# A change to a kernel

A Trainium2 kernel in Tile for eight cores. Each change is traced through the code before it is run; then its result is given, and at the end why.

## The inputs

From the reference program:

~~~python
D_MODEL = 1024
BATCH = 1
SEQ = 1024
DEPTH = 2
D_PLE = 256
N_MIXERS = 2
GDN_HEADS = 8
GDN_DK = 128
GDN_DV = 128
GDN_CONV = 4
GDN_CHUNK = 64
GDN_QK = GDN_HEADS * GDN_DK
GDN_V = GDN_HEADS * GDN_DV
GDN_IN = 2 * GDN_QK + 2 * GDN_V + 2 * GDN_HEADS
FOX_HEADS = 16
FOX_DH = 64
FOX_BLOCK = 128
FOX_W = FOX_HEADS * FOX_DH
FOX_IN = 4 * FOX_W + FOX_HEADS
N_GDN = (DEPTH + 1) // 2
N_FOX = DEPTH // 2
DN_ALPHA = (2 * DEPTH) ** 0.25
DN_BETA = (8 * DEPTH) ** -0.25
LN_EPS = 1e-5
RMS_EPS = 1e-6
kernel_name = 'hybrid_gdn_fox_deepnorm_ple'
F32 = jnp.float32
_drawn_inputs = setup_float32
def setup_float32(seed: int = 0) -> dict:
    key = jax.random.key(0)
    ks = jax.random.split(key, 20)
    nrm = jax.random.normal
    x = nrm(ks[0], (BATCH, SEQ, D_MODEL), F32)
    p = nrm(ks[1], (DEPTH, BATCH, SEQ, D_PLE), F32)
    ln_g = 1.0 + 0.02 * nrm(ks[2], (DEPTH, D_MODEL), F32)
    ln_b = 0.02 * nrm(ks[3], (DEPTH, D_MODEL), F32)
    ple_w_gate = nrm(ks[4], (DEPTH, D_MODEL, D_MODEL), F32) * D_MODEL ** -0.5
    ple_w_proj = nrm(ks[5], (DEPTH, D_PLE, D_MODEL), F32) * D_PLE ** -0.5
    gdn_w_in = nrm(ks[6], (N_GDN, D_MODEL, GDN_IN), F32) * D_MODEL ** -0.5
    gdn_conv_w = nrm(ks[7], (N_GDN, GDN_CONV, 2 * GDN_QK + GDN_V), F32) * GDN_CONV ** -0.5
    gdn_a_log = jnp.log(jax.random.uniform(ks[8], (N_GDN, GDN_HEADS), F32, 1.0, 16.0))
    dt = jnp.exp(jax.random.uniform(ks[9], (N_GDN, GDN_HEADS), F32, np.log(1e-3), np.log(1e-1)))
    gdn_dt_bias = dt + jnp.log(-jnp.expm1(-dt))
    gdn_norm_g = 1.0 + 0.02 * nrm(ks[10], (N_GDN, GDN_DV), F32)
    gdn_w_out = nrm(ks[11], (N_GDN, GDN_V, D_MODEL), F32) * (GDN_V ** -0.5) * DN_BETA
    fox_w_in = nrm(ks[12], (N_FOX, D_MODEL, FOX_IN), F32) * D_MODEL ** -0.5
    fox_b_f = jax.random.uniform(ks[13], (N_FOX, FOX_HEADS), F32, 1.0, 5.0)
    fox_q_norm_g = 1.0 + 0.02 * nrm(ks[14], (N_FOX, FOX_DH), F32)
    fox_k_norm_g = 1.0 + 0.02 * nrm(ks[15], (N_FOX, FOX_DH), F32)
    fox_w_out = nrm(ks[16], (N_FOX, FOX_W, D_MODEL), F32) * (FOX_W ** -0.5) * DN_BETA
    return {'x': x, 'p': p, 'ln_g': ln_g, 'ln_b': ln_b, 'ple_w_gate': ple_w_gate,
            'ple_w_proj': ple_w_proj, 'gdn_w_in': gdn_w_in, 'gdn_conv_w': gdn_conv_w,
            'gdn_a_log': gdn_a_log, 'gdn_dt_bias': gdn_dt_bias, 'gdn_norm_g': gdn_norm_g,
            'gdn_w_out': gdn_w_out, 'fox_w_in': fox_w_in, 'fox_b_f': fox_b_f,
            'fox_q_norm_g': fox_q_norm_g, 'fox_k_norm_g': fox_k_norm_g, 'fox_w_out': fox_w_out}
def setup_float32(seed=0):
    import zlib
    import numpy as np
    out = dict(_drawn_inputs(seed))
    spreads = {}
    factors = {'gdn_norm_g': 8.0, 'fox_q_norm_g': 8.0, 'fox_k_norm_g': 8.0}
    for name, (base, spread) in spreads.items():
        noise = np.random.default_rng([zlib.crc32(name.encode()), seed]).standard_normal(out[name].shape)
        drawn = base * np.exp(spread * noise) if base else spread * noise
        out[name] = __import__('jax').numpy.asarray(drawn.astype(out[name].dtype))
    for name, factor in factors.items():
        out[name] = (out[name] * factor).astype(out[name].dtype)
    return out
def setup_inputs():
    return {k: jnp.asarray(v).astype(jnp.bfloat16) for k, v in setup_float32(0).items()}
~~~

## The kernel

This version passes the check below. Parts that the changes do not touch are left out, as marked.

~~~python
import numpy as np
import ml_dtypes
from concourse import mybir
import concourse.bass as bass
from concourse.replica_groups import get_cc_xor_peer_info
BF = mybir.dt.bfloat16
F32 = mybir.dt.float32
AF = mybir.ActivationFunctionType
OP = mybir.AluOpType
AX = mybir.AxisListType
ALPHA = 4.0 ** 0.25
BIG = 1e30
GROUPS = [list(range(8))]
STAGE = 99
def input_shard_spec():
    return {}
def _odd(m, s, par):
    return m.reshape(128, 128 // (2 * s), 2, s)[:, :, par, :].reshape(128, 64)
def _consts():
    p = np.arange(128)
    r, c = p[:, None], p[None, :]
    full = [np.eye(128),
# ... lines 23 to 39 left out
    cb = np.concatenate(full, 1).astype(ml_dtypes.bfloat16)
# ... lines 41 to 46 left out
def kernel(tc, ins, outs):
    nc = tc.nc
    V, A, P, T, SY = nc.vector, nc.scalar, nc.gpsimd, nc.tensor, nc.sync
# ... lines 50 to 58 left out
    NCB = cb_np.shape[1] // 128
    x = ins["x"][0]
    gw = ins["gdn_w_in"][0]
    def bcl(ap, n=128):
        return ap.unsqueeze(2).broadcast_to([ap.shape[0], ap.shape[1], n])
    def bcm(ap, n):
        return ap.unsqueeze(1).broadcast_to([128, n, 128])
    with tc.sbuf_pool(name="main", bufs=1) as mp:
        cb = mp.tile([128, NCB, 128], BF, name="cb")
        ch = mp.tile([128, 8, 64], BF, name="ch")
        cf = mp.tile([128, 2, 128], F32, name="cf")
        ident = cb[:, 0, :]
        triu, ones = cf[:, 0, :], cf[:, 1, :]
        xown = mp.tile([128, 1024], BF, name="xown")
        oT = mp.tile([128, 8, 128], BF, name="oT")
        oR = mp.tile([128, 8, 128], BF, name="oR")
        wout = mp.tile([128, 8, 1024], BF, name="wout")
        wgate = mp.tile([128, 8, 1024], BF, name="wgate")
        fwqk = mp.tile([128, 8, 2064], BF, name="fwqk")
        lng = mp.tile([128, 2, 1024], BF, name="lng")
        lnb = mp.tile([128, 2, 1024], BF, name="lnb")
        gbb = mp.tile([128, 32], BF, name="gbb")
        uwc = mp.tile([128, 8, 2], BF, name="uwc")
        uwr = mp.tile([2, 1024], BF, name="uwr")
        gbr = mp.tile([32, 128], BF, name="gbr")
        gbc = mp.tile([128, 32], F32, name="gbc")
        ppj = mp.tile([128, 2, 1024], BF, name="ppj")
        fwv = mp.tile([128, 8, 1024], BF, name="fwv")
        pown = mp.tile([128, 2, 256], BF, name="pown")
        pT = mp.tile([128, 4, 128], BF, name="pT")
        x2 = mp.tile([128, 1024], BF, name="x2")
        x2T = mp.tile([128, 8, 128], BF, name="x2T")
        mhalf = mp.tile([128, 16], F32, name="mhalf")
        P.memset(mhalf[:], -0.5)
        mtmp = mp.tile([128, 1], F32, name="mtmp")
        epst = mp.tile([128, 2], F32, name="epst")
        P.memset(epst[:, 0:1], 1e-6)
        P.memset(epst[:, 1:2], 1e-5)
        def rsqa(dst, src, e, scale=1.0):
            s_i = A.activation(dst, src, AF.Sqrt, scale=scale, bias=epst[:, e:e + 1])
            V.reciprocal(dst, dst)
            return s_i
        rsv = []
        def rsq(dst, src, eps, scale=1.0):
            n = src.shape[1]
            rsv.append(V.tensor_scalar(out=dst, in0=src, scalar1=scale, scalar2=eps, op0=OP.mult, op1=OP.add))
            return P.tensor_tensor(out=dst, in0=dst, in1=mhalf[:, 0:n], op=OP.pow)
        def ln_rows(l, pst, after):
            gv = gbb[:].rearrange("p (l a k) -> p l a k", l=2, a=2)
            up = pst([128, 8, 2], F32)
            for m in range(8):
                for k in range(8):
                    T.matmul(up[:, m, :], lhsT=wgate[:, k, m * 128:(m + 1) * 128], rhs=gv[:, l, :, k], start=k == 0, stop=k == 7)
            with tc.issue_after(after.ins):
                V.tensor_copy(uwc[:], up[:])
        def ln_rows2(pst):
            ut = pst([2, 8, 128], BF)
            for m in range(8):
                T.transpose(ut[:, m, :], uwc[:, m, :], ident)
            V.tensor_copy(uwr[:], ut[:].rearrange("p m c -> p (m c)"))
        with tc.sbuf_pool(name="gdn", bufs=1) as gp, tc.psum_pool(name="psA", bufs=2) as pa:
            def PA(tag, shape, dt=F32):
                return pa.tile(shape, dt, tag=tag, name="pa_" + tag, bufs=2)
            xn = wout
            xT = gp.tile([128, 8, 1024], BF, name="xT")
            wz = gp.tile([128, 8, 128], BF, name="wz")
            wba = gp.tile([128, 8, 16], BF, name="wba")
            wba2 = gp.tile([128, 8, 2], BF, name="wba2")
            wqkv = gp.tile([128, 3, 8, 128], BF, name="wqkv")
            cwr = gp.tile([12, 128], BF, name="cwr")
            sel = gp.tile([24, 8, 128], BF, name="sel")
            alog = gp.tile([128, 1], BF, name="alog")
            dtb = gp.tile([128, 1], BF, name="dtb")
            ngc = gp.tile([128, 1], BF, name="ngc")
            ngf = gp.tile([128, 1], F32, name="ngf")
            wz0 = gp.tile([128, 256], BF, name="wz0")
            wproj = gp.tile([128, 4, 1024], BF, name="wproj")
            V.memset(wz0[:], 0.0)
            gwv = gw.rearrange("(k p) c -> p k c", p=128)
            def ldw(g):
                SY.dma_start(out=wqkv[:, g], in_=gwv[:, :, bass.ds(pid * 128 + g * 1024, 128)])
            def ldx(b):
                SY.dma_start(out=xn[:, b, :], in_=x[b * 128:(b + 1) * 128, :])
# ... lines 142 to 174 left out
            dg = gp.tile([128, 12, 128], BF, name="dg")
            cwT = gp.tile([128, 12], F32, name="cwT")
            hT = gp.tile([128, 3, 1028], BF, name="hT")
            for g in range(3):
                V.memset(hT[:, g, 0:3], 0.0)
            qkv = [gp.tile([128, 8, 128], BF, name=n) for n in ("qs", "ks", "vs")]
            ba = gp.tile([128, 8, 2], F32, name="ba")
            A.activation(mtmp[:], mhalf[:, 0:1], AF.Exp)
            def warm0(n, tag):
                w_ = PA(tag, [128, 256])
                for _ in range(n):
                    T.matmul(w_[:], lhsT=wz0[:, 0:128], rhs=wz0[:], start=True, stop=True)
            Rt = gp.tile([128, 8, 128], BF, name="Rt")
            Tt = gp.tile([128, 8, 128], BF, name="Tt")
            Xs = [gp.tile([128, 8, 128], BF, name=f"Xs{i}") for i in range(5)]
            def xpose(b):
                tp = PA(("x", "r")[b % 2], [128, 8, 128], BF)
                for k in range(8):
                    t_i = T.transpose(tp[:, k, :], xn[:, b, k * 128:(k + 1) * 128], ident)
                if b % 2 == 0:
                    V.tensor_copy(xT[:, :, b * 128:(b + 1) * 128], tp[:])
                else:
                    A.copy(xT[:, :, b * 128:(b + 1) * 128], tp[:])
                return t_i
            def proj_in(g, b0, nb, tag="pj", after=None):
                n = nb * 128
                hp = PA(tag, [128, n])
# ... lines 202 to 211 left out
            DT = gp.tile([128, 8, 128], F32, name="DT")
# ... lines 213 to 258 left out
            yy = gp.tile([128, 8, 2], F32, name="yy")
            ay = gp.tile([128, 8, 2], F32, name="ay")
            nea = gp.tile([128, 1], F32, name="nea")
            go = gp.tile([128, 8], F32, name="go")
            lbt = gp.tile([128, 8], F32, name="lbt")
            bo = gp.tile([128, 8], F32, name="bo")
            Gc = gp.tile([128, 8], F32, name="Gc")
            nGc = gp.tile([128, 8], F32, name="nGc")
            Gb = gp.tile([128, 8], F32, name="Gb")
            eG = gp.tile([128, 8, 2], F32, name="eG")
            eGd = gp.tile([128, 8], F32, name="eGd")
            beG = gp.tile([128, 8], F32, name="beG")
            glast = gp.tile([128, 8], F32, name="glast")
            Gs = gp.tile([128, 3, 8], BF, name="Gs")
            Gr = gp.tile([128, 8], F32, name="Gr")
            G24 = gp.tile([24, 128], BF, name="G24")
            DN = gp.tile([128, 8, 128], F32, name="DN")
            dgl = gp.tile([128, 8, 128], BF, name="dgl")
# ... lines 277 to 325 left out
            ss = gp.tile([128, 2, 8], F32, name="ss")
            kT = gp.tile([128, 8, 128], BF, name="kT")
            qT = gp.tile([128, 8, 128], BF, name="qT")
            kda = gp.tile([128, 8, 2, 128], BF, name="kda")
            vkb = gp.tile([128, 8, 2, 128], BF, name="vkb")
            Lb = gp.tile([128, 8, 128], BF, name="Lb")
            X6 = gp.tile([128, 8, 64], BF, name="X6")
            uw = hT[:].rearrange("p g t -> p (g t)")[:, 0:2048].rearrange("p (c a n) -> p c a n", a=2, n=128)
            AQ = wqkv[:, 0:2].rearrange("p a k n -> p (a k n)").rearrange("p (c a n) -> p c a n", a=2, n=128)
            sq2 = gp.tile([128, 2, 128], BF, name="sq2")
            szg = gp.tile([128, 8, 128], BF, name="szg")
            V.tensor_copy(ngf[:], ngc[:])
            pk = []
            def sumsq(h):
                c0 = h * 4
                cs = slice(c0, c0 + 4)
                for b in range(4):
                    V.tensor_tensor_reduce(out=Lb[:, c0 + b, :], in0=qkv[1][:, c0 + b, :], in1=qkv[1][:, c0 + b, :], scale=1.0, scalar=0.0,
                                           op0=OP.mult, op1=OP.add, accum_out=ss[:, 1, c0 + b:c0 + b + 1])
                pk.append(rsq(ss[:, 1, cs], ss[:, 1, cs], 4e-6))
# ... lines 346 to 360 left out
            def prep_q(h):
# ... lines 362 to 376 left out
                with tc.issue_after(pk[1].ins):
                    P.tensor_tensor(out=vkb[:, cs, 1, :], in0=k_, in1=bcl(beG[:, cs]), op=OP.mult)
                    P.tensor_tensor(out=vkb[:, cs, 0, :], in0=v_, in1=bcl(bo[:, cs]), op=OP.mult)
                    P.tensor_tensor(out=kda[:, cs, 0, :], in0=k_, in1=bcl(eGd[:, cs]), op=OP.mult)
            def par(ap, s, q):
                return ap.rearrange("p (n two s) -> p n two s", two=2, s=s)[:, :, q, :]
            def par2(t, cs, s, q):
                return t[:, cs, :].rearrange("p c (n two s) -> p c n two s", two=2, s=s)[:, :, :, q, :]
            def c4(ap, s):
                return ap.rearrange("p c (n s) -> p c n s", s=s)
            def bch(lev, s):
                return ch[:, lev, :].rearrange("p (n s) -> p n s", s=s).unsqueeze(1).broadcast_to([128, 4, 64 // s, s])
            def invert(g, lev):
# ... lines 390 to 402 left out
                if lev < 6:
                    X = Xs[lev - 1]
# ... lines 405 to 423 left out
            def mats(g):
                c0 = g * 2
                cs = slice(c0, c0 + 2)
                zp = PA("x", [128, 2, 256])
                for b in range(2):
                    T.matmul(zp[:, b, :], lhsT=Rt[:, c0 + b, :], rhs=vkb[:, c0 + b].rearrange("p a b -> p (a b)"), start=True, stop=True)
                A.copy(uw[:, cs].rearrange("p c a b -> p c (a b)"), zp[:])
                ap_ = PA("r", [128, 2, 2, 128])
                for b in range(2):
                    T.matmul(ap_[:, b, :, :], lhsT=uw[:, c0 + b, 1, :], rhs=kda[:, c0 + b, :, :], start=True, stop=False)
                    T.matmul(ap_[:, b, 1, :], lhsT=qkv[0][:, c0 + b, :], rhs=dgl[:, c0 + b, :], start=False, stop=True)
                V.tensor_copy(AQ[:, cs].rearrange("p c a b -> p (c a b)"), ap_[:].rearrange("p c a b -> p (c a b)"))
            Sb = [gp.tile([128, 128], BF, name=f"Sb{i}") for i in range(8)]
            oss = gp.tile([128, 8], F32, name="oss")
            ob = gp.tile([128, 8, 128], BF, name="ob")
            osq = gp.tile([128, 2, 128], BF, name="osq")
            def chain(c):
                sp = PA("t", [128, 128])
                T.matmul(sp[:], lhsT=kda[:, c, 0, :], rhs=uw[:, c, 0, :], start=True, stop=c == 0)
                if c > 0:
                    T.matmul(sp[:], lhsT=AQ[:, c, 0, :], rhs=Sb[c][:], start=False, stop=True)
                if c == 0:
                    V.tensor_copy(Sb[1][:], sp[:])
                else:
                    V.scalar_tensor_tensor(out=Sb[c + 1][:], in0=Sb[c][:], scalar=eG[:, c, 0:1], in1=sp[:], op0=OP.mult, op1=OP.add)
            def outs1(cl, tag):
                n = len(cl)
                op_ = PA(tag, [128, n, 128])
                for b, c in enumerate(cl):
                    T.matmul(op_[:, b, :], lhsT=kda[:, c, 1, :], rhs=uw[:, c, 0, :], start=True, stop=c == 0)
                    if c > 0:
                        mm = T.matmul(op_[:, b, :], lhsT=AQ[:, c, 1, :], rhs=Sb[c][:], start=False, stop=True)
                cs = slice(cl[0], cl[0] + n)
                for b, c in enumerate(cl):
                    a_i = A.activation(osq[:, b, :], op_[:, b, :], AF.Square, accum_out=oss[:, c:c + 1])
                p_i = rsq(oss[:, cs], oss[:, cs], 1e-6, 1.0 / 128)
                return cl, op_, mm, a_i, p_i, rsv[-1]
            def outs2(st_, tag2, after):
                cl, op_ = st_[:2]
                n = len(cl)
                cs = slice(cl[0], cl[0] + n)
                for b, c in enumerate(cl):
                    with tc.issue_after(after[b].ins):
                        V.scalar_tensor_tensor(out=ob[:, c, :], in0=op_[:, b, :], scalar=oss[:, c:c + 1], in1=szg[:, c, :], op0=OP.mult, op1=OP.mult)
                tp = PA(tag2, [128, n, 128], BF)
                for b, c in enumerate(cl):
                    t_i = T.transpose(tp[:, b, :], ob[:, c, :], ident)
                return t_i, V.tensor_scalar(out=oT[:, cs, :], in0=tp[:], scalar1=ngf[:], scalar2=None, op0=OP.mult)
# ... lines 472 to 555 left out
        def tail(l, xres, xo, wp, PT, done, pieces):
            xp = wp.tile([128, 1024], BF, name="xp")
            st = wp.tile([128, 2, 6], F32, name="st")
            mv = wp.tile([128, 2], F32, name="mv")
            ve = wp.tile([128, 1], F32, name="ve")
            rs = wp.tile([128, 1], F32, name="rs")
            hrs = wp.tile([128, 1], F32, name="hrs")
            ms = wp.tile([128, 2], BF, name="ms")
            msT = wp.tile([2, 128], BF, name="msT")
            nn = wp.tile([128, 1024], BF, name="nn")
            th = wp.tile([128, 1024], BF, name="th")
            xT_ = wp.tile([128, 8, 128], BF, name="xT_")
# ... lines 568 to 598 left out
            for q in range(pieces):
# ... lines 600 to 603 left out
                T.matmul(gpz[:], lhsT=msT[:], rhs=uwr[:, qs], start=False, stop=True)
                A.activation(th[:, qs], gpz[:], AF.Tanh, scale=hrs[:])
                V.tensor_tensor(out=th[:, qs], in0=th[:, qs], in1=ppj[:, l, qs], op=OP.mult)
                V.tensor_tensor(out=xo[:, qs], in0=nn[:, qs], in1=th[:, qs], op=OP.add)
                done(q)
            return rs_i
        with tc.sbuf_pool(name="fox", bufs=1, reuse_waits="tile") as fp:
            fwz = fp.tile([128, 8, 1024], BF, name="fwz")
            bfb = fp.tile([128, 16], BF, name="bfb")
            gc = fp.tile([128, 2], BF, name="gc")
            gcol = fp.tile([128, 1], F32, name="gcol")
            QK = fp.tile([128, 2, 8, 2, 128], BF, name="QK")
            with tc.psum_pool(name="psB", bufs=2) as pb:
                def PB(tag, shape, dt=F32):
                    return pb.tile(shape, dt, tag=tag, name="pb_" + tag, bufs={"pj": 6, "tp": 2}[tag])
                with tc.sbuf_pool(name="t0", bufs=1, reuse_waits="tile") as wp:
                    V.tensor_copy(fwz[:, :, 0:1], oR[:, :, 0:1])
                    for k in range(8):
                        SY.dma_start(out=fwz[:, k, :], in_=fwd[:, k, 3072:4096])
                    def to_x2T(hf):
                        tp = PB("tp", [128, 4, 128], BF)
                        for k in range(4):
                            T.transpose(tp[:, k, :], x2[:, hf * 512 + k * 128:hf * 512 + (k + 1) * 128], ident)
                        V.tensor_copy(x2T[:, hf * 4:hf * 4 + 4, :], tp[:])
                    rs_i = tail(0, xown, x2, wp, PB, to_x2T, 2)
                P_after = tc.issue_after(rs_i.ins)
                with P_after:
                    P.memset(QK[64:128], 0.0)
                SY.dma_start(out=bfb[:], in_=ins["fox_b_f"][0].partition_broadcast(128))
                for hh in range(2):
# ... lines 634 to 636 left out
                for h in range(2):
                    SY.dma_start(out=QK[64:68, h, :, 0, :], in_=qr_d[:, h * 1024:(h + 1) * 1024].rearrange("a (b c) -> a b c", c=128))
                lfsnd = fp.tile([128, 8, 6], BF, name="lfsnd")
                lfr = fp.tile([128, 8, 6], BF, name="lfr")
                vs_ = fp.tile([128, 8, 130], BF, name="vsend")
                vr = fp.tile([128, 8, 130], BF, name="vrecv")
                zsnd = fp.tile([128, 8, 128], BF, name="zsnd")
                zr = fp.tile([128, 8, 128], BF, name="zr")
                qkT = fp.tile([128, 8, 2, 128], BF, name="qkT")
                with tc.issue_after(rs_i.ins):
                    P.memset(vs_[:], 2.0)
                plast = [None]
                def proj(w, c0, n):
                    p_ = PB("pj", [128, n])
                    for k in range(8):
                        plast[0] = T.matmul(p_[:], lhsT=x2T[:, k, :], rhs=w[:, k, c0:c0 + n], start=k == 0, stop=k == 7)
                    return p_
                fy = fp.tile([128, 16], F32, name="fy")
                fa = fp.tile([128, 16], F32, name="fa")
                lfs = fp.tile([128, 8, 2], F32, name="lfs")
                fss = fp.tile([128, 2, 16], F32, name="fss")
                fsq = fp.tile([128, 2, 16, 64], BF, name="fsq")
                fn = fp.tile([128, 2, 16, 64], BF, name="fn")
                lf = fp.tile([128, 2, 8], F32, name="lf")
                pre = fp.tile([128, 2, 8], F32, name="pre")
                nch = fp.tile([128, 16], F32, name="nch")
                auxk = fp.tile([128, 16, 68], BF, name="auxk")
                auxq = fp.tile([128, 16, 68], BF, name="auxq")
                with tc.issue_after(rs_i.ins):
                    P.memset(pre[:], 0.0)
                    for a_ in (auxk, auxq):
                        P.memset(a_[:], 0.0)
                    P.memset(auxk[:, :, 64:65], 1.0)
                    aq_i = P.memset(auxq[:, :, 65:68], 1.0)
                og = fp.tile([128, 8, 1024], BF, name="og")
                with tc.issue_after(aq_i.ins):
                    for r_ in range(1, 8):
                        P.memset(og[:, r_, :], 0.0)
                zt = fp.tile([128, 2, 512], F32, name="zt")
                def zgate(hf, p_):
                    A.activation(zt[:, hf, :], p_[:], AF.Tanh, scale=0.5)
                    V.scalar_tensor_tensor(out=zsnd[:, hf * 4:hf * 4 + 4, :].rearrange("p a b -> p (a b)"), in0=zt[:, hf, :], scalar=1.0,
                                           in1=p_[:], op0=OP.add, op1=OP.mult)
                def qk_proj(qk, after):
                    for hf in range(2):
                        hs = slice(hf * 8, hf * 8 + 8)
                        p_ = proj(fwqk, qk * 1024 + hf * 512, 512)
                        p3 = p_[:].rearrange("p (h d) -> p h d", d=64)
                        with tc.issue_after(fln_i.ins):
                            A.activation(fsq[:, qk, hs, :], p3, AF.Square)
                        with tc.issue_after(after.ins):
                            V.tensor_reduce(out=fss[:, qk, hs], in_=fsq[:, qk, hs, :], axis=AX.X, op=OP.add)
                        s_i = rsqa(fss[:, qk, hs], fss[:, qk, hs], 0, 1.0 / 64)
                        fi = V.tensor_tensor(out=fn[:, qk, hs, :], in0=p3, in1=bcl(fss[:, qk, hs], 64), op=OP.mult)
                        tp = PB("tp", [128, 4, 128], BF)
                        for j in range(4):
                            T.transpose(tp[:, j, :], fn[:, qk, hf * 8 + 2 * j:hf * 8 + 2 * j + 2, :].rearrange("p a b -> p (a b)"), ident)
                        if qk == 0:
                            c_i = A.activation(qkT[:, hf * 4:hf * 4 + 4, qk, :], tp[:], AF.Identity, scale=gcol[:])
                        else:
                            c_i = A.copy(qkT[:, hf * 4:hf * 4 + 4, qk, :], tp[:])
                    return fi, s_i, c_i
                with tc.collective(replica_groups=GROUPS, shared_outs=[lfr[:], QK[0:64], vr[:]], sems=3) as cc:
                    r0, r1, r2 = cc.sems
                    fps = proj(fwqk, 2048, 16)
                    V.tensor_tensor(out=fy[:], in0=fps[:], in1=bfb[:], op=OP.add)
                    A.activation(fa[:], fy[:], AF.Abs)
                    A.activation(fa[:], fa[:], AF.Exp, scale=-1.0)
                    fln_i = A.activation(fa[:], fa[:], AF.Ln, bias=1.0)
                    V.scalar_tensor_tensor(out=lfs[:].rearrange("p a b -> p (a b)"), in0=fy[:], scalar=0.0, in1=fa[:], op0=OP.min, op1=OP.subtract)
                    for i in range(3):
                        lf_i = V.tensor_copy(lfsnd[:, :, 2 * i:2 * i + 2], lfs[:])
                        if i < 2:
                            V.tensor_tensor(out=lfs[:], in0=lfs[:], in1=lfsnd[:, :, 2 * i:2 * i + 2], op=OP.subtract)
                    i0 = cc.remote_dma_broadcast_einops(lfr[:], lfsnd[:], remote_sem=r0, rearrange="R P S F -> S P R F")
                    cc.wait_inc(r0, i0, acquire=[lfr[:]])
                    qk_proj(0, lf_i)
                    fn_i, s_i, c_i = qk_proj(1, lf_i)
                    with tc.issue_after(s_i.ins):
                        A.activation(mtmp[:], mhalf[:, 0:1], AF.Exp)
                    for hf in range(2):
                        p_ = proj(fwv, hf * 512, 512)
                        v_i = plast[0]
                        p4 = p_[:].rearrange("p (j a d) -> p j a d", a=2, d=64)
                        with tc.issue_after(c_i.ins):
                            A.copy(vs_[:].rearrange("p j (a d) -> p j a d", a=2)[:, hf * 4:hf * 4 + 4, :, 0:64], p4)
                    i1 = 0
                    for h in range(2):
                        i1 += cc.remote_dma_broadcast_einops(QK[0:64, h].rearrange("p b q t -> p b (q t)"), qkT[h * 64:h * 64 + 64].rearrange("p b q t -> p b (q t)"), remote_sem=r1, rearrange="R P S F -> S P R F")
                    cc.wait_inc(r1, i1, acquire=[QK[0:64]])
                    lfv = lf[:].rearrange("p h b -> p b h")
                    with tc.issue_after(fn_i.ins):
                        V.tensor_tensor(out=lfv, in0=lfr[:, :, 4:6], in1=lfr[:, :, 2:4], op=OP.add)
                    V.tensor_tensor(out=lfv, in0=lfv, in1=lfr[:, :, 0:2], op=OP.add)
                    for h in range(2):
                        V.tensor_tensor_scan(out=pre[:, h, 1:8], data0=ones[:, 0:7], data1=lf[:, h, 0:7], initial=0.0, op0=OP.mult, op1=OP.add)
                    cps = PB("tp", [128, 16])
                    with tc.issue_after(v_i.ins):
                        T.matmul(cps[:], lhsT=triu, rhs=lf[:].rearrange("p h b -> p (h b)"), start=True, stop=False)
                    cps_i = T.matmul(cps[:], lhsT=ones, rhs=pre[:].rearrange("p h b -> p (h b)"), start=False, stop=True)
                    V.tensor_scalar(out=nch[:], in0=cps[:], scalar1=-1.0, scalar2=None, op0=OP.mult)
                    for i in range(3):
                        ax_i = V.tensor_copy(auxk[:, :, 65 + i], nch[:])
                        if i < 2:
                            V.tensor_tensor(out=nch[:], in0=nch[:], in1=auxk[:, :, 65 + i], op=OP.subtract)
                    zp0 = PB("pj", [128, 512])
                    with tc.issue_after(cps_i.ins):
                        for k in range(4):
                            z_i = T.matmul(zp0[:], lhsT=x2T[:, k, :], rhs=fwz[:, k, 0:512], start=k == 0, stop=False)
                    for h in range(2):
                        tp = PB("tp", [68, 8, 128], BF)
                        for b in range(8):
                            with tc.issue_after(z_i.ins):
                                aux_i = T.transpose(tp[:, b, :], auxk[:, h * 8 + b, :], ident)
                        if h:
                            A.copy(QK[64:68, h, :, 1, :], tp[64:68, :, :])
                        else:
                            cc_i = V.tensor_copy(QK[64:68, h, :, 1, :], tp[64:68, :, :])
                    with tc.issue_after(aux_i.ins):
                        for k in range(4, 8):
                            zz_i = T.matmul(zp0[:], lhsT=x2T[:, k, :], rhs=fwz[:, k, 0:512], start=False, stop=k == 7)
                    with tc.issue_after(cc_i.ins):
                        zgate(0, zp0)
                    i2 = cc.remote_dma_broadcast_einops(vr[:], vs_[:], remote_sem=r2, rearrange="R P S F -> S P R F")
                    cc.wait_inc(r2, i2, acquire=[vr[:]])
            for k in range(8):
                SY.dma_start(out=wgate[:, k, :], in_=ins["ple_w_gate"][1][k * 128:(k + 1) * 128, :])
            ob1 = fp.tile([128, 8, 128], BF, name="ob1")
            ob2 = fp.tile([128, 8, 128], BF, name="ob2")
            units = [[(0, 7)], [(1, 7)], [(0, 0), (0, 6)], [(1, 0), (1, 6)], [(0, 1), (0, 5)], [(1, 1), (1, 5)],
                     [(0, 2), (0, 4)], [(1, 2), (1, 4)], [(0, 3), (1, 3)]]
            with tc.sbuf_pool(name="att", bufs=6) as ap, tc.psum_pool(name="psC", bufs=1, reuse_waits="tile") as pc:
                def PC(tag, shape, bufs, dt=F32):
                    return pc.tile(shape, dt, tag=tag, name="pc_" + tag, bufs=bufs)
                def pass1(u):
                    sp = PC("s1", [128, 8, 128], 2)
                    i0 = 0
                    for h, tb in units[u]:
                        for g0 in range(i0 // 4, (i0 + tb) // 4 + 1):
                            a, b = max(i0, g0 * 4), min(i0 + tb + 1, g0 * 4 + 4)
                            last = b == i0 + tb + 1
                            T.matmul(sp[:, a:b, :], lhsT=QK[:, h, tb, 0, :], rhs=QK[:, h, a - i0:b - i0, 1, :], start=True, stop=not last)
                            if last:
                                m_i = T.matmul(sp[:, b - 1, :], lhsT=ident, rhs=cb[:, 3, :], start=False, stop=True)
                        i0 += tb + 1
                    i0 = 0
                    for h, tb in units[u]:
                        r_i = V.tensor_reduce(out=auxq[:, h * 8 + tb, 64:65], in_=sp[:, i0:i0 + tb + 1, :].rearrange("p a b -> p (a b)"), axis=AX.X, op=OP.max, negate=True)
                        i0 += tb + 1
                    m = len(units[u])
                    tq = PC("tq", [68, 2, 128], 1, BF)
                    for i, (h, tb) in enumerate(units[u]):
                        T.transpose(tq[:, i, :], auxq[:, h * 8 + tb, :], ident)
                    (h0, t0), (h1, t1) = units[u][0], units[u][-1]
                    if m == 1:
                        dst = QK[64:68, h0, t0:t0 + 1, 0, :]
                    elif h0 == h1:
                        dst = QK[64:68, h0, t0:t1 + 1:t1 - t0, 0, :]
                    else:
                        dst = QK[64:68, 0:2, t0, 0, :]
                    A.copy(dst, tq[64:68, 0:m, :])
                    return m_i, r_i
                def pass2(u):
                    flat = [(i, h, tb, sb) for i, (h, tb) in enumerate(units[u]) for sb in range(tb + 1)]
                    po = PC("po", [128, 2, 65], 1)
                    pts = []
                    for bk in range(2):
                        sp = PC("s2", [128, 4, 128], 2)
                        for j, (i, h, tb, sb) in enumerate(flat[bk * 4:bk * 4 + 4]):
                            T.matmul(sp[:, j, :], lhsT=QK[:, h, sb, 1, :], rhs=QK[:, h, tb, 0, :], start=True, stop=sb != tb)
                            if sb == tb:
                                T.matmul(sp[:, j, :], lhsT=ident, rhs=cb[:, 1, :], start=False, stop=True)
                        pt = ap.tile([128, 4, 128], BF, name="pt")
                        A.activation(pt[:], sp[:], AF.Exp)
                        pts.append(pt)
                    for n, (i, h, tb, sb) in enumerate(flat):
                        T.matmul(po[:, i, :], lhsT=pts[n // 4][:, n % 4, :], rhs=vr[:, sb, h * 65:h * 65 + 65], start=sb == 0, stop=sb == tb)
                    m = len(units[u])
                    rl = ap.tile([128, 2], F32, name="rl")
                    last = V.reciprocal(rl[:, 0:m].unsqueeze(2), po[:, 0:m, 64:65])
                    for i, (h, tb) in enumerate(units[u]):
                        if u == 8 or (i == 0 and u > 3):
                            last = V.scalar_tensor_tensor(out=ob2[:, tb, h * 64:h * 64 + 64], in0=po[:, i, 0:64], scalar=rl[:, i:i + 1],
                                                          in1=zr[:, tb, h * 64:h * 64 + 64], op0=OP.mult, op1=OP.mult)
                            continue
                        A.activation(ob1[:, tb, h * 64:h * 64 + 64], po[:, i, 0:64], AF.Identity, scale=rl[:, i:i + 1])
                        P.tensor_tensor(out=ob2[:, tb, h * 64:h * 64 + 64], in0=ob1[:, tb, h * 64:h * 64 + 64], in1=zr[:, tb, h * 64:h * 64 + 64], op=OP.mult)
                    return last
                def to_oT(tbs):
                    tp = PC("s1", [128, 8, 128], 2, BF)
                    for tb in tbs:
                        T.transpose(tp[:, tb, :], ob2[:, tb, :], ident)
                    for a, b in ((0, 3), (4, 8)) if len(tbs) > 1 else ((3, 4),):
                        (V.tensor_copy if a == 3 else A.copy)(oT[:, a:b, :], tp[:, a:b, :])
                U = len(units)
                for s in range(U + 3):
                    last = pass2(s - 3) if s > 3 else None
                    if s == U + 1:
                        to_oT([0, 1, 2, 4, 5, 6, 7])
                    if s < U:
                        if last is None or s == 3:
                            p_i = pass1(s)
                        else:
                            with tc.issue_after(last.ins):
                                pass1(s)
                    if s == 0:
                        zp1 = PC("po", [128, 512], 1)
                    if 1 <= s <= 3:
                        for k in ((0, 1, 2), (3, 4), (5, 6, 7))[s - 1]:
                            with tc.issue_after(p_i[0].ins):
                                T.matmul(zp1[:], lhsT=x2T[:, k, :], rhs=fwz[:, k, 512:1024], start=k == 0, stop=k == 7)
                    if s == 2:
                        p2_i = p_i
                    if s == 3:
                        with tc.issue_after(p2_i[1].ins):
                            zgate(1, zp1)
                        with tc.collective(replica_groups=GROUPS, shared_outs=[zr[:]], sems=1) as cc:
                            (r3,) = cc.sems
                            i3 = cc.remote_dma_broadcast_einops(zr[:], zsnd[:], remote_sem=r3, rearrange="R P S F -> S P R F")
                            cc.wait_inc(r3, i3, acquire=[zr[:]])
                        last = pass2(0)
                        P.tensor_copy(wout[:, :, 0:1], zr[:, :, 0:1])
                        for k in range(8):
                            SY.dma_start(out=wout[:, k, :], in_=ins["fox_w_out"][0][k * 128:(k + 1) * 128, :])
                to_oT([3])
            with tc.collective(replica_groups=GROUPS, shared_outs=[oR[:]], sems=1) as cc:
                (r,) = cc.sems
                inc = cc.remote_dma_broadcast_einops(oR[:], oT[:], remote_sem=r, rearrange="R P S F -> S P R F")
                cc.wait_inc(r, inc, acquire=[oR[:]])
            with tc.sbuf_pool(name="fin", bufs=1, reuse_waits="tile") as wp, tc.psum_pool(name="psD", bufs=2, reuse_waits="tile") as pd:
                def PD(tag, shape, dt=F32):
                    return pd.tile(shape, dt, tag=tag, name="pd_" + tag, bufs={"pj": 4, "tp": 2}[tag])
                x3 = wp.tile([128, 1024], BF, name="x3")
                ln_rows(1, lambda sh, dt: PD("pj", sh, dt), last)
                ln_rows2(lambda sh, dt: PD("pj", sh, dt))
                wd = PD("pj", [128, 512])
                for _ in range(2):
                    T.matmul(wd[:], lhsT=ident, rhs=lng[:, 0, 0:512], start=True, stop=True)
                tail(1, x2, x3, wp, PD, lambda q: None, 4)
                hs = [slice(q * 256, (q + 1) * 256) for q in range(4)]
                with tc.collective(replica_groups=GROUPS, shared_outs=[og[:]], sems=4) as cc:
                    for arm in tc.SwitchCoreId([mybir.EngineType.Pool], n=128):
                        r = arm.logical % 8
                        if r:
                            to = get_cc_xor_peer_info(arm.logical, r)
                            for hf in range(4):
                                cc.remote_dma(og[:, r, hs[hf]], x3[:, hs[hf]], remote_sem=cc.sems[hf], pid=to.peer_pid,
                                              routing_id=to.peer_routing_id, dma_engine_mask=to.peer_dma_mask)
                        else:
                            cc.wait_entry_barrier(synchronizes=[og[:]])
                            inc = sum(bin(get_cc_xor_peer_info(arm.logical + q, q).peer_dma_mask).count("1") for q in range(1, 8))
# ... lines 888 to 893 left out
~~~

## The check

Each version is built for the chip and then run in the instruction-level simulator with its race detector on. The run must end, and the outputs must be finite and agree with the reference within bounds. A version can fail by a data race, a semaphore race, a deadlock, NaN or inf, wrong values, a read of memory that it has not written, or a refusal by the build. The simulator fills memory that was never written with NaN and refuses most reads of bytes that still belong to an earlier tile. Tile gives a tile its slot at its first write; tiles of one tag take their slots in the order in which the code first writes them, while other ready work may be reordered; a deadlock over slots is found when the kernel is built.

## Change 1, to the kernel above

~~~diff
--- before.py
+++ after.py
@@ -673,10 +673,12 @@
                     for r_ in range(1, 8):
                         P.memset(og[:, r_, :], 0.0)
                 zt = fp.tile([128, 2, 512], F32, name="zt")
-                def zgate(hf, p_):
-                    A.activation(zt[:, hf, :], p_[:], AF.Tanh, scale=0.5)
-                    V.scalar_tensor_tensor(out=zsnd[:, hf * 4:hf * 4 + 4, :].rearrange("p a b -> p (a b)"), in0=zt[:, hf, :], scalar=1.0,
-                                           in1=p_[:], op0=OP.add, op1=OP.mult)
+                zc = fp.tile([128, 2, 512], F32, name="zc")
+                def zgate(hf, p_, sq):
+                    sq(lambda: A.activation(zt[:, hf, :], p_[:], AF.Tanh, scale=0.5))
+                    sq(lambda: A.copy(zc[:, hf, :], p_[:]))
+                    P.tensor_tensor(out=zt[:, hf, :], in0=zt[:, hf, :], in1=zc[:, hf, :], op=OP.mult)
+                    P.tensor_tensor(out=zsnd[:, hf * 4:hf * 4 + 4, :].rearrange("p a b -> p (a b)"), in0=zt[:, hf, :], in1=zc[:, hf, :], op=OP.add)
                 def qk_proj(qk, after):
                     for hf in range(2):
                         hs = slice(hf * 8, hf * 8 + 8)
@@ -755,8 +757,7 @@
                     with tc.issue_after(aux_i.ins):
                         for k in range(4, 8):
                             zz_i = T.matmul(zp0[:], lhsT=x2T[:, k, :], rhs=fwz[:, k, 0:512], start=False, stop=k == 7)
-                    with tc.issue_after(cc_i.ins):
-                        zgate(0, zp0)
+                    zgate(0, zp0, lambda f: f())
                     i2 = cc.remote_dma_broadcast_einops(vr[:], vs_[:], remote_sem=r2, rearrange="R P S F -> S P R F")
                     cc.wait_inc(r2, i2, acquire=[vr[:]])
             for k in range(8):
@@ -768,25 +769,37 @@
             with tc.sbuf_pool(name="att", bufs=6) as ap, tc.psum_pool(name="psC", bufs=1, reuse_waits="tile") as pc:
                 def PC(tag, shape, bufs, dt=F32):
                     return pc.tile(shape, dt, tag=tag, name="pc_" + tag, bufs=bufs)
-                def pass1(u):
-                    sp = PC("s1", [128, 8, 128], 2)
+                last = {}
+                def seq(eng, f):
+                    if eng in last:
+                        with tc.issue_after(last[eng].ins):
+                            last[eng] = f()
+                    else:
+                        last[eng] = f()
+                U = len(units)
+                s1t, s2t, ptt, pot = {}, {}, {}, {}
+                flat = [[(i, h, tb, sb) for i, (h, tb) in enumerate(u_) for sb in range(tb + 1)] for u_ in units]
+                def S1(u):
+                    sp = s1t[u] = PC("s1", [128, 8, 128], 2)
                     i0 = 0
                     for h, tb in units[u]:
                         for g0 in range(i0 // 4, (i0 + tb) // 4 + 1):
                             a, b = max(i0, g0 * 4), min(i0 + tb + 1, g0 * 4 + 4)
-                            last = b == i0 + tb + 1
-                            T.matmul(sp[:, a:b, :], lhsT=QK[:, h, tb, 0, :], rhs=QK[:, h, a - i0:b - i0, 1, :], start=True, stop=not last)
-                            if last:
-                                m_i = T.matmul(sp[:, b - 1, :], lhsT=ident, rhs=cb[:, 3, :], start=False, stop=True)
+                            end = b == i0 + tb + 1
+                            seq("T", lambda: T.matmul(sp[:, a:b, :], lhsT=QK[:, h, tb, 0, :], rhs=QK[:, h, a - i0:b - i0, 1, :], start=True, stop=not end))
+                            if end:
+                                seq("T", lambda: T.matmul(sp[:, b - 1, :], lhsT=ident, rhs=cb[:, 3, :], start=False, stop=True))
                         i0 += tb + 1
+                def RED(u):
                     i0 = 0
                     for h, tb in units[u]:
-                        r_i = V.tensor_reduce(out=auxq[:, h * 8 + tb, 64:65], in_=sp[:, i0:i0 + tb + 1, :].rearrange("p a b -> p (a b)"), axis=AX.X, op=OP.max, negate=True)
+                        seq("V", lambda: V.tensor_reduce(out=auxq[:, h * 8 + tb, 64:65], in_=s1t[u][:, i0:i0 + tb + 1, :].rearrange("p a b -> p (a b)"), axis=AX.X, op=OP.max, negate=True))
                         i0 += tb + 1
+                def TQ(u):
                     m = len(units[u])
                     tq = PC("tq", [68, 2, 128], 1, BF)
                     for i, (h, tb) in enumerate(units[u]):
-                        T.transpose(tq[:, i, :], auxq[:, h * 8 + tb, :], ident)
+                        seq("T", lambda: T.transpose(tq[:, i, :], auxq[:, h * 8 + tb, :], ident))
                     (h0, t0), (h1, t1) = units[u][0], units[u][-1]
                     if m == 1:
                         dst = QK[64:68, h0, t0:t0 + 1, 0, :]
@@ -794,71 +807,88 @@
                         dst = QK[64:68, h0, t0:t1 + 1:t1 - t0, 0, :]
                     else:
                         dst = QK[64:68, 0:2, t0, 0, :]
-                    A.copy(dst, tq[64:68, 0:m, :])
-                    return m_i, r_i
-                def pass2(u):
-                    flat = [(i, h, tb, sb) for i, (h, tb) in enumerate(units[u]) for sb in range(tb + 1)]
-                    po = PC("po", [128, 2, 65], 1)
-                    pts = []
-                    for bk in range(2):
-                        sp = PC("s2", [128, 4, 128], 2)
-                        for j, (i, h, tb, sb) in enumerate(flat[bk * 4:bk * 4 + 4]):
-                            T.matmul(sp[:, j, :], lhsT=QK[:, h, sb, 1, :], rhs=QK[:, h, tb, 0, :], start=True, stop=sb != tb)
-                            if sb == tb:
-                                T.matmul(sp[:, j, :], lhsT=ident, rhs=cb[:, 1, :], start=False, stop=True)
-                        pt = ap.tile([128, 4, 128], BF, name="pt")
-                        A.activation(pt[:], sp[:], AF.Exp)
-                        pts.append(pt)
-                    for n, (i, h, tb, sb) in enumerate(flat):
-                        T.matmul(po[:, i, :], lhsT=pts[n // 4][:, n % 4, :], rhs=vr[:, sb, h * 65:h * 65 + 65], start=sb == 0, stop=sb == tb)
+                    seq("A", lambda: A.copy(dst, tq[64:68, 0:m, :]))
+                def S2(u, bk):
+                    sp = PC("s2", [128, 4, 128], 2)
+                    s2t[u, bk] = sp
+                    for j, (i, h, tb, sb) in enumerate(flat[u][bk * 4:bk * 4 + 4]):
+                        seq("T", lambda: T.matmul(sp[:, j, :], lhsT=QK[:, h, sb, 1, :], rhs=QK[:, h, tb, 0, :], start=True, stop=sb != tb))
+                        if sb == tb:
+                            seq("T", lambda: T.matmul(sp[:, j, :], lhsT=ident, rhs=cb[:, 1, :], start=False, stop=True))
+                def EXP(u, bk):
+                    pt = ptt[u, bk] = ap.tile([128, 4, 128], BF, name="pt")
+                    seq("A", lambda: A.activation(pt[:], s2t[u, bk][:], AF.Exp))
+                def PV(u):
+                    po = pot[u] = PC("po", [128, 2, 65], 1)
+                    for n, (i, h, tb, sb) in enumerate(flat[u]):
+                        seq("T", lambda: T.matmul(po[:, i, :], lhsT=ptt[u, n // 4][:, n % 4, :], rhs=vr[:, sb, h * 65:h * 65 + 65], start=sb == 0, stop=sb == tb))
+                def on_dve(u, i):
+                    return u >= U - 2 or (i == 0 and u > 3)
+                rls = {}
+                def RL(u):
+                    po = pot[u]
                     m = len(units[u])
-                    rl = ap.tile([128, 2], F32, name="rl")
-                    last = V.reciprocal(rl[:, 0:m].unsqueeze(2), po[:, 0:m, 64:65])
+                    rl = rls[u] = ap.tile([128, 2], F32, name="rl")
+                    seq("V", lambda: V.reciprocal(rl[:, 0:m].unsqueeze(2), po[:, 0:m, 64:65]))
                     for i, (h, tb) in enumerate(units[u]):
-                        if u == 8 or (i == 0 and u > 3):
-                            last = V.scalar_tensor_tensor(out=ob2[:, tb, h * 64:h * 64 + 64], in0=po[:, i, 0:64], scalar=rl[:, i:i + 1],
-                                                          in1=zr[:, tb, h * 64:h * 64 + 64], op0=OP.mult, op1=OP.mult)
-                            continue
-                        A.activation(ob1[:, tb, h * 64:h * 64 + 64], po[:, i, 0:64], AF.Identity, scale=rl[:, i:i + 1])
-                        P.tensor_tensor(out=ob2[:, tb, h * 64:h * 64 + 64], in0=ob1[:, tb, h * 64:h * 64 + 64], in1=zr[:, tb, h * 64:h * 64 + 64], op=OP.mult)
-                    return last
+                        if on_dve(u, i):
+                            seq("V", lambda: V.scalar_tensor_tensor(out=ob2[:, tb, h * 64:h * 64 + 64], in0=po[:, i, 0:64], scalar=rl[:, i:i + 1],
+                                                                    in1=zr[:, tb, h * 64:h * 64 + 64], op0=OP.mult, op1=OP.mult))
+                def OB(u):
+                    for i, (h, tb) in enumerate(units[u]):
+                        if not on_dve(u, i):
+                            seq("A", lambda: A.activation(ob1[:, tb, h * 64:h * 64 + 64], pot[u][:, i, 0:64], AF.Identity, scale=rls[u][:, i:i + 1]))
+                            P.tensor_tensor(out=ob2[:, tb, h * 64:h * 64 + 64], in0=ob1[:, tb, h * 64:h * 64 + 64], in1=zr[:, tb, h * 64:h * 64 + 64], op=OP.mult)
                 def to_oT(tbs):
                     tp = PC("s1", [128, 8, 128], 2, BF)
                     for tb in tbs:
-                        T.transpose(tp[:, tb, :], ob2[:, tb, :], ident)
+                        seq("T", lambda: T.transpose(tp[:, tb, :], ob2[:, tb, :], ident))
                     for a, b in ((0, 3), (4, 8)) if len(tbs) > 1 else ((3, 4),):
-                        (V.tensor_copy if a == 3 else A.copy)(oT[:, a:b, :], tp[:, a:b, :])
-                U = len(units)
-                for s in range(U + 3):
-                    last = pass2(s - 3) if s > 3 else None
-                    if s == U + 1:
-                        to_oT([0, 1, 2, 4, 5, 6, 7])
+                        if a == 3:
+                            seq("V", lambda: V.tensor_copy(oT[:, a:b, :], tp[:, a:b, :]))
+                        else:
+                            seq("A", lambda: A.copy(oT[:, a:b, :], tp[:, a:b, :]))
+                def zmm(ks):
+                    for k in ks:
+                        seq("T", lambda: T.matmul(zp1[:], lhsT=x2T[:, k, :], rhs=fwz[:, k, 512:1024], start=k == 0, stop=k == 7))
+                S1(0)
+                S1(1)
+                RED(0)
+                zp1 = PC("po", [128, 512], 1)
+                zmm((0, 1, 2))
+                for s in range(U + 1):
+                    if s + 1 < U:
+                        RED(s + 1)
                     if s < U:
-                        if last is None or s == 3:
-                            p_i = pass1(s)
-                        else:
-                            with tc.issue_after(last.ins):
-                                pass1(s)
-                    if s == 0:
-                        zp1 = PC("po", [128, 512], 1)
-                    if 1 <= s <= 3:
-                        for k in ((0, 1, 2), (3, 4), (5, 6, 7))[s - 1]:
-                            with tc.issue_after(p_i[0].ins):
-                                T.matmul(zp1[:], lhsT=x2T[:, k, :], rhs=fwz[:, k, 512:1024], start=k == 0, stop=k == 7)
-                    if s == 2:
-                        p2_i = p_i
-                    if s == 3:
-                        with tc.issue_after(p2_i[1].ins):
-                            zgate(1, zp1)
+                        TQ(s)
+                    if s + 2 < U:
+                        S1(s + 2)
+                    if s < 2:
+                        zmm(((3, 4, 5), (6, 7))[s])
+                    if s == 1:
+                        zgate(1, zp1, lambda f: seq("A", f))
                         with tc.collective(replica_groups=GROUPS, shared_outs=[zr[:]], sems=1) as cc:
                             (r3,) = cc.sems
                             i3 = cc.remote_dma_broadcast_einops(zr[:], zsnd[:], remote_sem=r3, rearrange="R P S F -> S P R F")
                             cc.wait_inc(r3, i3, acquire=[zr[:]])
-                        last = pass2(0)
                         P.tensor_copy(wout[:, :, 0:1], zr[:, :, 0:1])
                         for k in range(8):
                             SY.dma_start(out=wout[:, k, :], in_=ins["fox_w_out"][0][k * 128:(k + 1) * 128, :])
+                    if s == U:
+                        to_oT([0, 1, 2, 4, 5, 6, 7])
+                    if s > 0:
+                        PV(s - 1)
+                    if s < U:
+                        S2(s, 0)
+                        S2(s, 1)
+                        EXP(s, 0)
+                    if s > 0:
+                        RL(s - 1)
+                        OB(s - 1)
+                    if s < U:
+                        EXP(s, 1)
                 to_oT([3])
+                last = last["V"]
             with tc.collective(replica_groups=GROUPS, shared_outs=[oR[:]], sems=1) as cc:
                 (r,) = cc.sems
                 inc = cc.remote_dma_broadcast_einops(oR[:], oT[:], remote_sem=r, rearrange="R P S F -> S P R F")
~~~

### Trace

1. The diff, hunk by hunk.
 - Hunk 1: new `zc` [128,2,512] F32 in "fox"; `zgate` becomes two A ops (tanh to `zt`, copy to `zc`) and two P ops that write `zt` and `zsnd`.
 - Hunk 2: `zgate(0, zp0, ...)` loses its `issue_after(cc_i.ins)`.
 - Hunk 3: `pass1` is split into `S1`, `RED`, `TQ`; `last` becomes a dict and `seq` chains each engine. Tags s1, tq.
 - Hunk 4: `pass2` is split into `S2`, `EXP`, `PV`, `RL`, `OB`; the loop is software-pipelined; the zr collective moves to s == 1; `last = last["V"]`. Tags s2, po, pt, rl.

2. Value of `zgate`. The old form was `(zt + 1) * p`. The new form is `zt = zt*zc`, then `zsnd = zt + zc`, which is the same expression with `zc` = p in F32. The order copy, multiply, add follows from true dependencies on `zt` and `zc`. All P operands are SBUF tiles; the Trainium skill's PSUM page bars GpSimd from PSUM, and `zp0`/`zp1` are read only by A here. Shapes: [128,512] against `zsnd[:, hf*4:hf*4+4, :]` flattened to 512.

3. Space: `zc` adds 4096 bytes per partition. Printed "main" tiles come to about 111,400 bytes without `cb`; "fox" with `zc` to about 78,900; "fin" to about 10,500 as printed ("att" is smaller, 6×1024 plus small `rl`). That is about 200,800 plus `cb` (256 bytes per block, NCB in left-out lines). Usable space is about 212,992. The remainder is about 12,000 bytes, over 40 blocks of `cb`. The exact total cannot be formed, but nothing printed brings it near the limit. PSUM in psC: s1 4 KiB × 2 = 4 banks, s2 2, tq 1, po 1, so 8, unchanged.

4. Does dropping `issue_after(cc_i.ins)` lose a needed order? That edge constrained V's place in the queue, and `zgate` now has no V op. Data edges remain: A reads `zp0` after its k = 7 matmul. The new P ops sit before the r2 broadcast in the code. They need A, PE and lfr from the r0 wait, and nothing that another core sends after r2. No cross-core circle follows.

5. Python names. `seq` calls its lambda at once, so late binding of `a, b, end, i0, tb` is harmless. `seq` assigns `last[eng]`, an item, so the closure works; `last = last["V"]` runs after the last `seq` call. That entry is the copy of `to_oT([3])` (a == 3 selects V), so `ln_rows(1, ..., last)` gets a V instruction for its V copy. `zmm` reads `zp1`, bound before its first call.

6. First trips by hand.
 - Before the loop: S1(0), S1(1) fill both s1 slots; RED(0); `zp1` takes po; k = 0,1,2.
 - s=0: RED(1), TQ(0), copy 0, S1(2) reuses the slot of S1(0), whose reader RED(0) is already written; k = 3,4,5; S2(0,0), S2(0,1), EXP(0,0), EXP(0,1).
 - s=1: RED(2), TQ(1), S1(3) after RED(1); k = 6,7 closes `zp1`; `zgate(1)`; collective; PV(0) takes po; S2(1,·) take the slots that EXP(0,·) read; EXP(1,0), RL(0), OB(0), EXP(1,1).

7. Is PV(0) free of `zp1`? All accessors of `zp1` are eight matmuls and two A ops, all written before PV(0). On A the order is copy 1, tanh, copy of `zp1`, EXP(1,0). A waits for PE's k = 7, which precedes PV(0) on PE. No circle.

8. Middle trip s=5.
 - V: RED(6), RL(4), including one `scalar_tensor_tensor` for i = 0.
 - PE: TQ(5), S1(7), PV(4), S2(5,0), S2(5,1).
 - A: copy 5, EXP(5,0), OB(4), EXP(5,1).
 PV(4) needs po from unit 3, last read by RL(3) and OB(3) in trip 4, and pt from EXP(4,1), also trip 4. OB(4) needs RL(4), which needs PV(4), earlier on PE. RED(6) needs S1(6) of trip 4. pt has 6 slots for at most four live tiles. Every request for a slot comes in the code after the last access of the tile it displaces, and each chain follows code order, so slots and chains cannot form a cycle.

9. Last trips.
 - s=7: RED(8), no S1. s=8: TQ(8), PV(7), S2(8,·), RL(7).
 - s=9: `to_oT([0,1,2,4,5,6,7])`, PV(8), RL(8); then `to_oT([3])`.
 Units 0 to 7 cover both heads for every tb but 3. Units 7 and 8 are wholly on V, so `OB` skips them; units 0 to 3 go through A and P; units 4 to 6 split. Each `ob2` block is written once before its transpose. The copies read `tp[0:3]` and `tp[4:8]`, skipping unwritten block 3. `on_dve` tests the same condition in `RL` and `OB`.

10. QK rows 64:68: could S1(s+2), now written after copy s, read a changed query? Copy s writes only unit s's (h, tb); S1 reads unit s+2's query, and the units are disjoint. S1(u) precedes copy u, S2(u) follows it. At most, a conservative tracker adds an edge in code order.

11. PSUM accumulation. In s1, unit 2 puts two groups in bank 0; the first is closed by its ident matmul before the second's `start=True`. In po, i = 0 finishes all its sb before i = 1 starts, and the T chain fixes that. `zp1` is open across S1, TQ and S2, which lie in other banks. The skill's zero region is one bank, so its bits stay.

12. Bank conflicts. V's product from po[:,0] and A's from po[:,1] share a bank, and such reads collide on the chip; both are accesses of one `po` tile, which Tile serializes per bank. A's two `zgate` reads are on one engine.

13. The zr collective at s == 1: `zsnd` halves 0 and 1 are written by P earlier in the code; readers of `zr` (wout touch, OB(0), RL(4) onward) come after `wait_inc(r3, i3, acquire=[zr[:]])`. The semaphore is used once per block, as written. `wout` DMAs stay behind the P touch. All cores run the collectives in the same order.

14. Weighing. No fault was found. The riskiest new access is PV(0) overwriting the po bank used by `zp1`; it is closed by `zgate(1, zp1, lambda f: seq("A", f))` being written before `PV(s - 1)` at s = 1, with Tile waiting for its release. Residual doubt is the 4 KiB of `zc` beside the left-out tiles. The forecast is a pass.

Verdict before the run: it passes the check (chance of passing: 91 in 100).

### Result

The version passed the check.

## Why change 1 passed

A near version read memory that it had not written, or went out of bounds:

~~~text
concourse.bass_interp.WorkerFailure: Worker process crashed during simulation: 1 (exit code 1), 2 (exit code 1), 3 (exit code 1), 4 (exit code 1), 5 (exit code 1), 6 (exit code 1), 7 (exit code 1), 8 (exit code 1)
Worker 1 raised RuntimeError: Attempt to read data for sbuf tensor zr_1505 (id: 117) accessed memory that's potentially conflicting with
- wproj_147 (line 135, id: 43)
(The other workers' errors are in this exception's `raised`, and on stderr.)
~~~

From that version to this one:

~~~diff
--- before.py
+++ after.py
@@ -868,4 +868,11 @@
                     if s == 1:
                         zgate(1, zp1, lambda f: seq("A", f))
+                        with tc.collective(replica_groups=GROUPS, shared_outs=[zr[:]], sems=1) as cc:
+                            (r3,) = cc.sems
+                            i3 = cc.remote_dma_broadcast_einops(zr[:], zsnd[:], remote_sem=r3, rearrange="R P S F -> S P R F")
+                            cc.wait_inc(r3, i3, acquire=[zr[:]])
+                        P.tensor_copy(wout[:, :, 0:1], zr[:, :, 0:1])
+                        for k in range(8):
+                            SY.dma_start(out=wout[:, k, :], in_=ins["fox_w_out"][0][k * 128:(k + 1) * 128, :])
                     if s == U:
                         to_oT([0, 1, 2, 4, 5, 6, 7])
@@ -881,12 +888,4 @@
                     if s < U:
                         EXP(s, 1)
-                    if s == 1:
-                        with tc.collective(replica_groups=GROUPS, shared_outs=[zr[:]], sems=1) as cc:
-                            (r3,) = cc.sems
-                            i3 = cc.remote_dma_broadcast_einops(zr[:], zsnd[:], remote_sem=r3, rearrange="R P S F -> S P R F")
-                            cc.wait_inc(r3, i3, acquire=[zr[:]])
-                        P.tensor_copy(wout[:, :, 0:1], zr[:, :, 0:1])
-                        for k in range(8):
-                            SY.dma_start(out=wout[:, k, :], in_=ins["fox_w_out"][0][k * 128:(k + 1) * 128, :])
                 to_oT([3])
                 last = last["V"]
~~~

The easiest place to break was the first read of `zr`. In trip s = 1, `OB(s - 1)` is `OB(0)`. Unit 0 is `(0, 7)`, which `on_dve` rejects, so `P.tensor_tensor` reads `in1=zr[:, 7, 0:64]`. This version writes the zr collective before that call: `cc.wait_inc(r3, i3, acquire=[zr[:]])` declares the count, and this core's later accesses of `zr` wait for it.

The near version differs only in that block's place: after `EXP(s, 1)` under a second `if s == 1:`, hence after `OB(0)`. There `OB(0)` is the first access of `zr` in code order. No receive into it and no wait for one is written before that read. The simulator stopped on a read of `zr_1505` as conflicting with `wproj_147`, an earlier "gdn" tile. The message names both tensors but not the instruction; `OB(0)` is the only `zr` access written before the collective there, and the only one that the diff puts behind it.

The deciding rule comes from the code's order, the settled meaning of `wait_inc`, and the message. In the kernel before the change, the collective stood before `last = pass2(0)`, which protected the same read.

On a chip. No chip run of this version is shown, and a pass in the simulator leaves that open.

The trace in hindsight. The forecast was right. Step 13 decided it: it lists `OB(0)` among the readers that come after `wait_inc(r3, i3, acquire=[zr[:]])`, exactly the order the near version lacks. The sums recount to 111,404 bytes for the printed "main" tiles without `cb` and 78,888 for "fox" with `zc`. Step 14 named PV(0) on the `zp1` bank as the riskiest access; the near run points to the `zr` read instead. The pass settles step 14's doubt about `zc` beside the left-out tiles, since the build found space. Step 3 rested on the unseen size of `cb`.

To carry over. When a loop that reads a collective's result is software-pipelined, find the first trip in which any stage reads the received tile, and check that the collective and its `wait_inc(..., acquire=...)` are written before that stage, inside the same trip or earlier.
